# A change to a kernel

A Trainium2 kernel in raw Bass. Each change is traced through the code before it is run; then its result is given, and at the end why.

## The inputs

From the reference program:

~~~python
D_MODEL = 1024
BATCH = 1
SEQ = 256
DEPTH = 1
HEAD_DIM = 64
DA_HEADS = 8
DA_V_DIM = 2 * HEAD_DIM
NSA_HEADS = 16
NSA_GROUPS = 2
NSA_HPG = NSA_HEADS // NSA_GROUPS
CMP_BLOCK = 32
CMP_STRIDE = 16
CMP_HIDDEN = 256
SLC_BLOCK = 64
SLC_TOPN = 16
WIN = 512
Q_BLOCK = 128
SLC_Q_BLOCK = 64
D_FF = 2816
ROPE_THETA = 10000.0
EPS = 1e-6
NEG_INF = -1e30
FORCE_SCORE = 1e9
DA_QK_W = DA_HEADS * 2 * HEAD_DIM
DA_V_W = DA_HEADS * DA_V_DIM
NSA_Q_W = NSA_HEADS * HEAD_DIM
NSA_KV_W = NSA_GROUPS * HEAD_DIM
NSA_GATE_W = 3 * NSA_HEADS
IN_WIDTHS = (DA_QK_W, DA_QK_W, DA_V_W, NSA_Q_W) + (NSA_KV_W,) * 6 + (NSA_GATE_W, D_MODEL, D_MODEL)
D_IN = sum(IN_WIDTHS)
DEPTH_2 = 2
N_A_LAYERS = DEPTH_2 // 2
N_B_LAYERS = DEPTH_2 - N_A_LAYERS
CONV_WIDTH = 31
N_HEADS = 16
HEAD_DIM_2 = D_MODEL // N_HEADS
D_FF_2 = 4 * D_MODEL
D_PLE = 256
NEG_BIG = -1e30
_drawn_inputs = setup_inputs
def setup_inputs(seed=0):
    out = dict(first_inputs(seed))
    for name, value in second_inputs(seed + 1).items():
        if name != "x":
            out[name + "_2"] = value
    return out
def setup_inputs(seed=0):
    import zlib
    import numpy as np
    out = dict(_drawn_inputs(seed))
    spreads = {}
    factors = {'da_head_norm': 2.89,
     'cmp_pos': 3.552,
     'ffn2_norm': 3.022,
     'mix_norm_2': 3.41,
     'conv_b_pw1_2': 8.0,
     'conv_b_dw_2': 4.125,
     'conv_ln_g_2': 3.139,
     'conv_ln_b_2': 8.0,
     'conv_b_pw2_2': 2.698,
     'kv_norm_2': 5.931,
     'ple_norm_2': 8.0}
    for name, (base, spread) in spreads.items():
        noise = np.random.default_rng([zlib.crc32(name.encode()), seed]).standard_normal(out[name].shape)
        drawn = base * np.exp(spread * noise) if base else spread * noise
        out[name] = __import__('jax').numpy.asarray(drawn.astype(out[name].dtype))
    for name, factor in factors.items():
        out[name] = (out[name] * factor).astype(out[name].dtype)
    return out
~~~

## The kernel

This version passes the check below. Parts that the changes do not touch are left out, as marked.

~~~python
from contextlib import ExitStack
import numpy as np
import concourse.bass as bass
from concourse import mybir
F32 = mybir.dt.float32
F32R = mybir.dt.float32r
BF16 = mybir.dt.bfloat16
ALU = mybir.AluOpType
ACT = mybir.ActivationFunctionType
AX_X = mybir.AxisListType.X
P = 128
T = 256
TT = T // P
D = 1024
KD = D // P
F1 = 2816
F2 = 4096
CH = 512
RING = 4
# ... lines 20 to 24 left out
TAPS = 31
LAM_INIT = 0.2
# ... lines 27 to 32 left out
GAINS = ["ffn1_norm", "mix_norm", "ffn2_norm", "mix_norm_2.0", "mix_norm_2.1", "kv_norm_2", "ffn_norm_2.0",
         "ffn_norm_2.1", "ple_norm_2.0", "ple_norm_2.1", "conv_ln_g_2", "conv_ln_b_2", "conv_b_dw_2", "da_head_norm"]
GAIN = {n: i for i, n in enumerate(GAINS)}
def constants():
# ... lines 37 to 50 left out
    pos = (i[:, None] + P * np.arange(TT)[None, :]).astype(f)
# ... lines 52 to 62 left out
CONST_AT = constants()[1]
N_CONST = CONST_AT["causal"][0]
# ... lines 65 to 68 left out
def plan(W):
    def kview(w):
        return w.rearrange("(kt p) n -> p kt n", p=P)
    def layer(name, chunks):
# ... lines 73 to 81 left out
    def plain(w, n, k_units, width=CH, start=0, reader="dve"):
        v = kview(w)
        return [Chunk([(v, start + i * width)], width, k_units, reader) for i in range(n)]
# ... lines 85 to 115 left out
    for u, (c, _, _) in enumerate(units):
# ... lines 117 to 124 left out
T_GROUPS = [("norm0", 4), ("ffn1_up", 11), ("norm1", 4), ("y_da", 4), ("y_ns", 4), ("m", 4), ("norm2", 4),
            ("ffn2_up", 11), ("norm3", 4), ("norm4", 4), ("up0", 16), ("norm5", 4), ("emb0", 1), ("norm6", 4),
            ("norm6q", 4), ("y_fox", 4), ("norm7", 4), ("up1", 16), ("norm8", 4), ("emb1", 1)]
T_AT = {}
_n = 0
# ... lines 130 to 136 stand in the diff
for _name, _k in A_GROUPS:
    A_AT[_name] = _n
    _n += _k
ACT_PARTS = {"ffn1_up": 0, "ffn2_up": 11, "pw1": 22, "up0": 26, "up1": 34}
class Steps:
    def __init__(self, eng, sem):
        self.eng, self.sem, self.n, self.loop = eng, sem, 0, 0
    def done(self, ins):
        ins.then_inc(self.sem, 1)
        self.n += 1
        self.eng.wait_ge(self.sem, self.n + self.loop)
def block_kernel(nc, W, consts, out):
    layers, order, units = plan(W)
    with ExitStack() as ctx:
        sb = lambda n, s, d=F32: ctx.enter_context(nc.sbuf_tensor(n, s, d))
        sem = lambda n: ctx.enter_context(nc.semaphore(n))
        def scoped(*specs):
            with ExitStack() as c:
                return [c.enter_context(nc.sbuf_tensor(n, sh, d)) for n, sh, d in specs]
# ... lines 156 to 164 left out
        cst = sb("cst", [P, N_CONST])
        identb = sb("identb", [P, P], BF16)
        causalb = sb("causalb", [P, 2 * P], BF16)
        gcol = sb("gcol", [P, len(GAINS), KD])
        taps = sb("taps", [P, KD, TAPS])
# ... lines 170 to 173 left out
        pos = sb("pos", [P, 2, 16])
        lam = sb("lam", [P, 8])
# ... lines 176 to 217 left out
        sc = s[:].rearrange("p a b c -> p (a b c)")[:, 0:512].rearrange("p (t h n) -> p t h n", t=TT, h=HEADS)
        pc = xn[:].rearrange("p a b -> p (a b)")[:, 0:1024].rearrange("p (t h n) -> p t h n", t=TT, h=HEADS)
# ... lines 220 to 230 stand in the diff
        cos_x = s[:].rearrange("p a b c -> p (a b c)")[:, 1024:1152].rearrange("p (t d) -> p t d", t=TT)
        sin_x = s[:].rearrange("p a b c -> p (a b c)")[:, 1152:1280].rearrange("p (t d) -> p t d", t=TT)
        ps = ctx.enter_context(nc.psum_tensor("ps", [P, 8, CH], F32))
# ... lines 234 to 236 left out
        def const(name):
            o, w = CONST_AT[name]
            return cst[:, o:o + w]
        ident = const("ident")
# ... lines 241 to 254 left out
        tr_done = sem("tr_done")
        t_hi = sem("t_hi")
        t_lo = sem("t_lo")
        aux_tr = sem("aux_tr")
        aux_cp = sem("aux_cp")
        dve_step = sem("dve_step")
# ... lines 261 to 266 stand in the diff
        sum_dve = sem("sum_dve")
        sum_act = sem("sum_act")
        rstd_ready = sem("rstd_ready")
        xn_ready = sem("xn_ready")
        lam_sum = sem("lam_sum")
        lam_exp = sem("lam_exp")
# ... lines 273 to 328 left out
            return n, loops
        block = ctx.enter_context(nc.Block())
# ... lines 331 to 337 stand in the diff
                if u >= RING or i is not None:
                    sp.wait_ge(lo_ready, u + 1 + per * shift)
                for q, (v, col) in enumerate(c.cols):
                    dst = raw[:, u % RING, 0:nk * width(c)].rearrange("p (k h w) -> p k h w", k=nk, w=c.width)[:, :, q, :]
                    cols = slice(col, col + c.width) if i is None else bass.ds(col + step * i, c.width)
                    sp.dma_start(dst, v[:, k0:k0 + nk, cols]).then_inc((raw_a, raw_b)[q][u % RING], 16)
# ... lines 344 to 356 left out
            for h in range(2):
                sp.wait_ge(out_ready, h + 1)
                sp.dma_start(out.rearrange("b (t p) d -> p (b t) d", p=P)[:, :, h * CH:(h + 1) * CH],
                             x[:, :, h * CH:(h + 1) * CH]).then_inc(out_done, 16)
            sp.wait_ge(out_done, 32)
        def split_shape(u):
            c, _, nk = units[u]
            return slice(0, nk * width(c))
        NORM = {n: i for i, n in enumerate(["norm0", "norm1", "norm2", "fin0", "norm3", "norm4", "norm5", "norm6",
                                            "norm7", "norm8", "fin1"])}
        SRC = {n: i + 1 for i, n in enumerate(["y_da", "y_ns", "m", "y_fox"])}
        def half_ready(name, h):
# ... lines 369 to 375 stand in the diff
        ATT = {"da": 0, "ns": 8, "fox": 24}
        ATT_STEPS = {"da": 4, "ns": 8, "fox": 4}
# ... lines 378 to 380 left out
        TAP_BATCHES = [range(k, min(k + 8, TAPS)) for k in range(0, TAPS, 8)]
        @block.gpsimd
        def _(pool):
# ... lines 384 to 389 left out
            for k in range(2):
                g.memset(half[:, 8 + k:9 + k], -0.5).then_inc(read_dve, 1)
                g.memset(half[:, 10 + k:11 + k], -0.5).then_inc(read_act, 1)
                g.memset(half[:, 12 + k:13 + k], -0.5).then_inc(t_lo, 1)
            steps.done(g.memset(half[:, 14:32], -0.5))
            def rsqrt(n, name):
                pool.wait_ge(sum_dve, 2 * n + 2)
                pool.wait_ge(sum_act, 2 * n + 2)
                steps.done(g.tensor_tensor(out=mean[:, 2:4], in0=sums[:, 0:2], in1=sums[:, 2:4], op=ALU.add))
# ... lines 399 to 404 stand in the diff
                pool.dma_start(w2k[:, :, d_, :], w2[0].rearrange("(k p) d -> p k d", p=P)).then_inc(w2_in, 16)
            pool.dma_start(w2v[:], w2[1].rearrange("(k p) d -> p k d", p=P)).then_inc(w2_in, 16)
            rsqrt(NORM["norm1"], "norm1")
# ... lines 408 to 421 left out
            pool.dma_start(fin_gain, W["final_norm"].rearrange("(a d) -> a d", a=1).partition_broadcast(P)).then_inc(fin_in, 16)
            pool.wait_ge(read_dve, 2 + layers["ffn2_down"][1].nth_read)
            pool.dma_start(b_pw1[:], W["conv_b_pw1_2"].partition_broadcast(P)).then_inc(conv_in, 16)
            pool.dma_start(b_pw2[:], W["conv_b_pw2_2"].partition_broadcast(P)).then_inc(conv_in, 16)
            g.memset(ubuf[:, :, 0:TAPS - 1], 0.0).then_inc(zero_ready, 1)
            rsqrt(NORM["fin0"], "fin0")
            rsqrt(NORM["norm3"], "norm3")
            for ct in POOL_TILES:
                pool.wait_ge(aux_cp, A_AT["glu"] + ct // 2 + 1)
# ... lines 431 to 440 left out
            steps.done(g.tensor_tensor(out=stat[:, 1, :], in0=stat[:, 0, :], in1=half[:, 0:2], op=ALU.pow))
            g.tensor_tensor(out=diag_w[:, 0:2, :], in0=ident.unsqueeze(1).broadcast_to([P, TT, P]),
                            in1=stat[:, 1, :].unsqueeze(2).broadcast_to([P, TT, P]), op=ALU.mult).then_inc(std_ready, 1)
            rsqrt(NORM["norm4"], "norm4")
            pool.wait_ge(read_dve, 2 + layers["down0"][1].nth_read)
            pool.dma_start(emb[:], W["p_2"][0].rearrange("b (t p) d -> p (b t) d", p=P)).then_inc(emb_in, 16)
# ... lines 447 to 458 stand in the diff
            pool.wait_ge(read_dve, 2 + layers["down1"][1].nth_read)
            pool.dma_start(emb[:], W["p_2"][1].rearrange("b (t p) d -> p (b t) d", p=P)).then_inc(emb_in, 16)
            rsqrt(NORM["norm8"], "norm8")
            rsqrt(NORM["fin1"], "fin1")
# ... lines 463 to 488 stand in the diff
                turn = per // RING
                act.wait_ge(unit_used, u + 1 + per * k)
                act.wait_ge(raw_a[u % RING], 16 * (u // RING + 1) + 16 * turn * k)
                if len(c.cols) == 2:
                    act.wait_ge(raw_b[u % RING], 16 * c.second[u] + 16 * turn * k)
                n = split_shape(u)
                a.activation(w_hi[:, u % RING, n], raw[:, u % RING, n], ACT.Copy).then_inc(hi_ready, 1)
            def split_next(c, i=None, per=0):
                end = c.u0 + len(c.units)
                for u in range(end - len(c.units) + AHEAD, min(end + AHEAD, len(units))):
                    split(u, i, per)
            def chunk_done(c, i=None, per=0):
# ... lines 501 to 507 stand in the diff
                for j in groups:
                    t = T_AT[name] + j
# ... lines 510 to 516 left out
            def norm(name, gain, h):
                n = NORM[name]
                if gain:
                    hi_groups(name, hT_hi, gain, range(2 * h, 2 * h + 2))
                if n or h:
                    act.wait_ge(sum_act, 2 * n + h)
                act.wait_ge(*half_ready(name, h))
                a.activation(xn[:, 0, CH:2 * CH], x[:, 1, h * CH:(h + 1) * CH], ACT.Square,
# ... lines 525 to 533 stand in the diff
            def up(name, func, w):
                chunks = layers[name]
                n, loops = pairs(name, 1)
                groups = w // 256
                loops = (n - 2) // 2
                dst = gT_hi[:].rearrange("p k t -> p (k t)")
                def one(j, i=None):
# ... lines 541 to 544 left out
                    for t in range(TT):
                        ins = a.activation(s[:, c.index % 2, t, 0:w], ps[:, 2 * (c.index % 2) + t, 0:w], func,
                                           scale=rstd[:, t:t + 1])
# ... lines 548 to 566 left out
            def attention(kind):
                for tok in range(TT):
                    w = P * (tok + 1)
                    for q in range(ATT_STEPS[kind]):
# ... lines 571 to 574 left out
                        for b in range(2):
                            for m in range(2):
                                o = m * 2 + b if kind == "fox" else b * 2 + m
                                ins = a.activation(probs[:, st % 2, (2 * b + m) * T:(2 * b + m) * T + w],
                                                   ps[:, 2 * (st % 2) + b, m * w:m * w + w], ACT.Exp,
# ... lines 580 to 595 stand in the diff
            for c in layers["in_b"]:
                split_next(c)
            act.wait_ge(gl_ready, 1)
            a.activation(gates[:], gl[:], ACT.Sigmoid).then_inc(gates_ready, 1)
            for v, c in enumerate(layers["cmp"]):
                split_next(c)
# ... lines 602 to 604 left out
            a.activation(sc[:], sc[:], ACT.Exp).then_inc(cmp_exp, 1)
# ... lines 606 to 647 left out
            for n, ct in enumerate(PE_TILES):
                act.wait_ge(conv_pe, n + 1)
                a.activation(conv[:, ct], ps[:, n, 0:T], ACT.Identity,
                             bias=gcol[:, GAIN["conv_b_dw_2"], ct:ct + 1]).then_inc(conv_act, 1)
# ... lines 652 to 654 left out
            def silu(ct):
                if ct % 2 == 0:
                    act.wait_ge(normed, ct // 2 + 1)
                a.activation(conv[:, ct], conv[:, ct], ACT.Silu, scale=gcol[:, GAIN["conv_ln_g_2"], ct:ct + 1],
                             bias=gcol[:, GAIN["conv_ln_b_2"], ct:ct + 1]).then_inc(silu_done, 1)
# ... lines 660 to 666 left out
            def ffn_ple(i, n_b, n_c, gain_c):
                up(f"up{i}", ACT.Relu, 512)
                residual(f"down{i}", n_b, f"ple_norm_2.{i}")
                act.wait_ge(tr_done, T_AT[f"emb{i}"] + 1)
# ... lines 671 to 682 left out
            a.activation(fz[:, 2], fz[:, 1], ACT.Exp).then_inc(f_exp, 1)
# ... lines 684 to 694 left out
        def _(dve):
            v = nc.vector
            steps = Steps(dve, dve_step)
            def split(u, i=None, per=0):
                k = 0 if i is None else i
                dve.wait_ge(hi_ready, u + 1 + per * k)
                n = split_shape(u)
                v.tensor_tensor(w_lo[:, u % RING, n], raw[:, u % RING, n], w_hi[:, u % RING, n].bitcast(F32),
                                ALU.subtract).then_inc(lo_ready, 1)
            def split_next(c, i=None, per=0):
                end = c.u0 + len(c.units)
                for u in range(end - len(c.units) + AHEAD, min(end + AHEAD, len(units))):
                    split(u, i, per)
# ... lines 708 to 711 left out
            def lo_groups(name, hi, lo, gain=None, groups=range(4)):
                for j in groups:
# ... lines 714 to 721 left out
                    ins.then_inc(t_lo, 1)
            def norm(name, gain, h):
# ... lines 724 to 729 left out
                v.tensor_tensor_reduce(out=xn[:, 0, 0:CH], in0=x[:, 0, h * CH:(h + 1) * CH],
                                       in1=x[:, 0, h * CH:(h + 1) * CH], scale=1.0, scalar=0.0, op0=ALU.mult,
                                       op1=ALU.add, accum_out=sums[:, 2 * h:2 * h + 1]).then_inc(sum_dve, 1)
# ... lines 733 to 742 left out
            def up(name, w, off):
# ... lines 744 to 762 left out
                def lag(j, i=None):
                    for q in range(groups):
# ... lines 765 to 769 left out
                        v.tensor_tensor(lo[:, sl], psT[:, t % 2, :], hi[:, sl].bitcast(F32),
                                        ALU.subtract).then_inc(t_lo, 1)
                one(0)
                with dve.Fori(0, loops) as i:
                    one(1, i)
                    one(2, i)
# ... lines 776 to 784 stand in the diff
                    for t in range(TT):
                        ins = v.scalar_tensor_tensor(out=x[:, t, h * CH:(h + 1) * CH], in0=bank(c, t), scalar=scale,
                                                     in1=x[:, t, h * CH:(h + 1) * CH], op0=ALU.mult, op1=ALU.add)
                    ins.then_inc(read_dve, 1)
                norm(norm_name, gain, 1)
# ... lines 790 to 800 left out
            def aux(name, j=0):
                n = A_AT[name] + j
                dve.wait_ge(aux_tr, n + 1)
                return psT[:, n % 4, :]
            def copied(ins):
                ins.then_inc(aux_cp, 1)
            def copy_groups(name, first, dst, scale):
                for j in range(4):
# ... lines 809 to 841 stand in the diff
            steps.done(ins)
            mix_flat = mixbuf[:].rearrange("p a b c -> p (a b c)")
            in_a, in_b = layers["in_a"], layers["in_b"]
            before = steps.n
# ... lines 846 to 856 left out
            for j, c in enumerate(in_a[4:8]):
                split_next(c)
                chunk_done(c)
                dst = (v_da, v_da, qa, qa)[j]
# ... lines 861 to 909 left out
            copied(v.tensor_copy(ksT[:].rearrange("p g t -> p (g t)"), aux("kk", 0)))
            copied(v.tensor_copy(kwT[:].rearrange("p g t -> p (g t)"), aux("kk", 1)))
            dve.wait_ge(aux_cp, A_AT["raw_cmp"] + 2)
            for k in range(2):
                for g_ in range(2):
                    src = cin[k][:, g_, :].rearrange("p (n j) -> p j n", j=8)
# ... lines 916 to 921 left out
            v.tensor_tensor(blocks_lo[:], blk_full, blocks_hi[:].bitcast(F32), ALU.subtract).then_inc(blocks_ready, 1)
            copy_groups("q_cmp", 0, kT, QSCALE)
# ... lines 924 to 950 left out
            dve.wait_ge(aux_cp, A_AT["s_cmp"] + 1)
            scf = sc.rearrange("p t h n -> p (t h) n")
            steps.done(v.tensor_reduce(cstat[:, 0, :], scf, AX_X, ALU.max))
            v.tensor_tensor(scf, scf, cstat[:, 0, :].unsqueeze(2).broadcast_to([P, 32, 16]), ALU.subtract).then_inc(cmp_sub, 1)
# ... lines 955 to 973 left out
            def attention(kind, o_out):
# ... lines 975 to 979 left out
                def maxima(q):
                    st, tok, _, w = info(q)
# ... lines 982 to 985 left out
                def scale(q):
# ... lines 987 to 1022 left out
                for q in range(total + 4):
# ... lines 1024 to 1029 left out
                    done = q - 3
# ... lines 1031 to 1047 left out
            v.tensor_reduce(cstat[:, 0, 0:16], sqv.rearrange("p (h e) -> p h e", e=P), AX_X, ALU.add).then_inc(y_sum, 1)
# ... lines 1049 to 1091 left out
            def convolve(n):
                for ct, k in todo[:n]:
                    if k:
                        dve.wait_ge(dve_step, last_step[ct])
                        ins = v.scalar_tensor_tensor(out=conv[:, ct], in0=ubuf[:, ct, k:k + T],
                                                     scalar=taps[:, ct, k:k + 1], in1=conv[:, ct],
                                                     op0=ALU.mult, op1=ALU.add)
                    else:
                        dve.wait_ge(aux_cp, A_AT["glu"] + ct // 2 + 1)
                        ins = v.tensor_scalar(conv[:, ct], ubuf[:, ct, 0:T], taps[:, ct, 0:1],
                                              gcol[:, GAIN["conv_b_dw_2"], ct:ct + 1], ALU.mult, ALU.add)
                    if k < TAPS - 1:
                        ins.then_inc(dve_step, 1)
                        steps.n += 1
                        last_step[ct] = steps.n
                    else:
                        ins.then_inc(conv_dve, 1)
                del todo[:n]
            for j, c in enumerate(chunks):
                split_next(c)
                chunk_done(c)
                for t in range(TT):
                    ins = v.scalar_tensor_tensor(out=s[:, c.index % 2, t, :].rearrange("p (h n) -> p h n", h=2),
                                                 in0=bank(c, t).rearrange("p (h n) -> p h n", h=2),
                                                 scalar=rstd[:, t:t + 1], in1=bp[:, :, 256 * j:256 * j + 256],
                                                 op0=ALU.mult, op1=ALU.add)
                ins.then_inc(read_dve, 1)
                dve.wait_ge(act_part, ACT_PARTS["pw1"] + j + 1)
                for t in range(TT):
                    ins = v.tensor_tensor(s[:, c.index % 2, t, 0:256], s[:, c.index % 2, t, 0:256],
# ... lines 1122 to 1132 stand in the diff
                cp = conv[:, 2 * q:2 * q + 2]
                v.tensor_tensor(cp, cp, ps[:, 2, 0:T].unsqueeze(1).broadcast_to([P, 2, T]),
                                ALU.subtract).then_inc(centred, 1)
            for t in range(TT):
                ins = v.tensor_tensor(x[:, t, :], x[:, t, :], b_pw2[:], ALU.add)
# ... lines 1138 to 1140 left out
            v.tensor_scalar(stat[:, 0, :], ps[:, 3, 0:TT], EPS, None, ALU.add).then_inc(std_ready, 1)
            dve.wait_ge(std_spread, 1)
            dve.wait_ge(dve_step, steps.n)
            for q in range(KD // 2):
                cp = conv[:, 2 * q:2 * q + 2]
                v.tensor_tensor(cp, cp, ps[:, 2, 0:T].unsqueeze(1).broadcast_to([P, 2, T]), ALU.mult).then_inc(normed, 1)
            for ct in range(KD):
                dve.wait_ge(cT_hi, ct + 1)
                v.tensor_tensor(hT_lo[:, ct, :], conv[:, ct], hT_hi[:, ct, :].bitcast(F32), ALU.subtract).then_inc(cT_lo, 1)
            residual("pw2", 1.0, "norm4", "ffn_norm_2.0")
            def ffn_ple(i, n_b, n_c, gain_c):
                up(f"up{i}", 512, 0)
                residual(f"down{i}", 1.0, n_b, f"ple_norm_2.{i}")
                dve.wait_ge(t_hi, T_AT[f"emb{i}"] + 1)
                v.tensor_tensor(eT_lo[:].rearrange("p k t -> p (k t)"), psT[:, 0, :],
                                eT_hi[:].rearrange("p k t -> p (k t)").bitcast(F32), ALU.subtract).then_inc(t_lo, 1)
# ... lines 1157 to 1175 left out
            for j, c in enumerate(layers["kv"]):
                split_next(c)
                chunk_done(c)
                dst = (kf, kf, vf, vf)[j]
# ... lines 1180 to 1194 left out
            steps.done(v.tensor_scalar(fz[:, 0], fz[:, 0], 0.0, None, ALU.min))
            lo_groups("norm6q", hT_hi, hT_lo, "mix_norm_2.1")
            dve.wait_ge(f_ln, 1)
            for d_ in range(3):
# ... lines 1199 to 1206 stand in the diff
                    dve.wait_ge(zero_ready, 2)
                    v.tensor_copy(bias_l[0:16, :], cum[0:16, :])
                    for h in range(4):
# ... lines 1210 to 1215 stand in the diff
                ins.then_inc(read_dve, 1)
            dve.wait_ge(read_dve, 2 + layers["q"][1].nth_read)
# ... lines 1218 to 1233 left out
        def _(pe):
            t_ = nc.tensor
# ... lines 1236 to 1265 left out
            g_hi, g_lo = tokens(gT_hi, 1), tokens(gT_lo, 0)
            y_hi, y_lo = tokens(yT_hi, 1), tokens(yT_lo, 0)
            def need_groups(name):
                return lambda kt: pe.wait_ge(t_lo, 2 + T_AT[name] + kt // 2 + 1)
            def transposes(name, src, src_count):
                if src_count:
                    pe.wait_ge(xn_ready, src_count)
                if T_AT[name]:
                    pe.wait_ge(t_lo, 2 + T_AT[name])
# ... lines 1275 to 1281 left out
            def norm_t(name, h):
                if h == 0 and T_AT[name]:
                    pe.wait_ge(t_lo, 2 + T_AT[name])
                pe.wait_ge(*half_ready(name, h))
                for j in (2 * h, 2 * h + 1):
                    for k in range(2):
                        for t in range(TT):
                            kt = 2 * j + k
# ... lines 1290 to 1299 stand in the diff
                        before = (len(c.units) - (1 if len(c.units) < 4 else 2), lambda: norm_t(norm_out, 0))
                    products(c, lhs_hi, lhs_lo, need=need if j == 0 else None, before=before)
            def paired(name, lhs_hi, lhs_lo, need=None, norm_in=None):
# ... lines 1303 to 1316 left out
            def up(name, w, norm_name):
# ... lines 1318 to 1321 left out
                def tr(j, i=None):
# ... lines 1323 to 1325 left out
                    for q in range(groups):
                        t0 = T_AT[name] + j * groups + q
                        pe.wait_ge(t_lo, t0 + 1 + k_ * groups)
# ... lines 1329 to 1333 left out
                need = need_groups(norm_name)
# ... lines 1335 to 1343 left out
                    one(1, i)
                    one(2, i)
# ... lines 1346 to 1354 stand in the diff
                    pe.wait_ge(aux_cp, n - 3)
                return psT[:, n % 4, :]
            def aux_groups(name, first, src):
                for j in range(4):
                    b = aux_bank(name, first + j)
                    for k in range(2):
                        for t in range(TT):
# ... lines 1362 to 1384 stand in the diff
            for k in range(2):
                b = aux_bank("raw_cmp", k)
                for g_ in range(2):
                    for t in range(TT):
                        ins = t_.transpose(b[:, (g_ * TT + t) * P:(g_ * TT + t + 1) * P],
                                           kvd[:, t, k, g_].rearrange("p u d -> p (u d)"), ident)
                ins.then_inc(aux_tr, 1)
            for k in range(2):
# ... lines 1393 to 1397 left out
                ins.then_inc(aux_tr, 1)
            aux_groups("q_cmp", 0, lambda kt, t: qa[:, t, kt * P:(kt + 1) * P])
# ... lines 1400 to 1410 left out
            ins.then_inc(aux_tr, 1)
            pe.wait_ge(aux_cp, A_AT["hidden_cmp"] + 1)
# ... lines 1413 to 1417 left out
            ins.then_inc(aux_tr, 1)
# ... lines 1419 to 1423 left out
            ins.then_inc(aux_tr, 1)
            pe.wait_ge(aux_cp, A_AT["vc"] + 1)
# ... lines 1426 to 1431 left out
            ins.then_inc(aux_tr, 1)
            pe.wait_ge(cmp_p, 1)
            for t in range(TT):
# ... lines 1435 to 1438 left out
                ins.then_inc(aux_tr, 1)
# ... lines 1440 to 1510 left out
            pe.wait_ge(aux_cp, A_AT["qk_da"] + 8)
# ... lines 1512 to 1517 left out
            pe.wait_ge(aux_cp, A_AT["q_ns"] + 4)
# ... lines 1519 to 1534 left out
            def turn_glu(j):
# ... lines 1536 to 1542 left out
                ins.then_inc(aux_tr, 1)
# ... lines 1544 to 1549 left out
            for n, ct in enumerate(PE_TILES):
                pe.wait_ge(aux_cp, A_AT["glu"] + ct // 2 + 1)
# ... lines 1552 to 1561 left out
            for n, (sem_, count, ct) in enumerate(ready):
# ... lines 1563 to 1577 left out
            plain("pw2", h_hi, h_lo, lambda kt: pe.wait_ge(cT_lo, kt + 2), norm_out="norm4")
            def ffn_ple(i, n_a, n_b, n_c):
# ... lines 1580 to 1582 left out
                def turn_embedding():
                    pe.wait_ge(emb_in, 16 * (i + 1))
                    pe.wait_ge(t_lo, 2 + t0)
# ... lines 1586 to 1591 left out
                for j, c in enumerate(layers[f"ple{i}"]):
                    banks_free(c)
                    if c.reader == "act":
                        if j == 0:
                            before = (1, lambda: norm_t(n_b, 1))
                        else:
                            before = (1, lambda: norm_t(n_c, 0)) if n_c else None
# ... lines 1599 to 1601 left out
                    else:
                        products(c, e_hi, e_lo, need=lambda kt: pe.wait_ge(t_lo, 2 + t0 + 1))
# ... lines 1604 to 1607 left out
            def cumulate_and_turn_k():
                pe.wait_ge(lf_ready, 1)
                pe.wait_ge(t_lo, 2 + T_AT["norm6q"] + 4)
                b = aux_bank("cum")
                t_.matmul(b[0:48, 0:T], lfd[:, 0].rearrange("p u h -> p (u h)"), tri[:, P:3 * P], start=True, stop=False)
                t_.matmul(b[0:48, 0:T], lfd[:, 1].rearrange("p u h -> p (u h)"), tri[:, 0:2 * P], start=False,
                          stop=True).then_inc(aux_tr, 1)
                pe.wait_ge(read_dve, 2 + layers["kv"][1].nth_read)
                aux_groups("k_fox", 0, lambda kt, t: kf[:, t, kt * P:(kt + 1) * P])
            for j, c in enumerate(layers["q"]):
                banks_free(c)
                products(c, h_hi, h_lo, need=need_groups("norm6q") if j == 0 else None,
                         before=(0, cumulate_and_turn_k) if j == 1 else None)
# ... lines 1621 to 1636 left out
def kernel(**inputs):
# ... lines 1638 to 1649 left out
    consts = nc.dram_tensor("in_constants_dram", table.shape, _mybir.dt.from_np(table.dtype), kind="ExternalInput").ap()
# ... lines 1651 to 1654 left out
~~~

## The check

Each version is built for the chip and then run in the instruction-level simulator with its race detector on. The run must end, and the outputs must be finite and agree with the reference within bounds. A version can fail by a data race, a semaphore race, a deadlock, NaN or inf, wrong values, a read of memory that it has not written, or a refusal by the build. The simulator fills memory that was never written with NaN and refuses most reads of bytes that still belong to an earlier tile. The race detector takes semaphore waits and drains, with what follows from them, as order. Queue order serves between TensorE's matmuls and transposes, except in the row-tile case below; on another engine it does not order a compute instruction's write after an earlier compute instruction's read, whatever the distance. It also counts as data races, when nothing orders them, two engines on one PSUM bank and 32-partition quadrant, reads included; two matmuls from different row tiles of one tiling mode into one bank and quadrant; and two Pool instructions in which different Q7 cores both read or both write the same 16 partitions, the cores being counted from each operand's start partition. A wait on an engine's compute instruction covers its earlier compute instructions. Most reads of SBUF or PSUM bytes last written under another tensor's name are refused, padding included.

## Change 1, to the kernel above

~~~diff
--- before.py
+++ after.py
@@ -130,7 +130,7 @@
 for _name, _k in T_GROUPS:
     T_AT[_name] = _n
     _n += _k
-A_GROUPS = [("const", 4), ("raw_cmp", 2), ("kk", 2), ("q_cmp", 4), ("hidden_cmp", 1), ("kc", 1), ("vc", 1), ("s_cmp", 1),
+A_GROUPS = [("gain0", 1), ("const", 4), ("raw_cmp", 2), ("kk", 2), ("q_cmp", 4), ("hidden_cmp", 1), ("kc", 1), ("vc", 1), ("s_cmp", 1),
             ("p_cmp", 2), ("qk_da", 8), ("q_ns", 4), ("glu", 4), ("cum", 1), ("k_fox", 4), ("q_fox", 4)]
 A_AT = {}
 _n = 0
@@ -220,11 +220,13 @@
         kvd = xn[:].rearrange("p t (v g u d) -> p t v g u d", v=4, g=2, u=2)
         probs = s[:].rearrange("p a b c -> p a (b c)")
         probsT = xn
-        rows_g = s[:].rearrange("p a b c -> p (a b c)")[:, 1024:1152]
-        rows_w = s[:].rearrange("p a b c -> p (a b c)")[:, 0:1024]
-        lam_in = s[:].rearrange("p a b c -> p (a b c)")[:, 1536:1792].rearrange("p (a d) -> p a d", a=4)
-        causal_in = s[:].rearrange("p a b c -> p (a b c)")[:, 1408:1536]
-        rows_p = s[:].rearrange("p a b c -> p (a b c)")[:, 1152:1408]
+        rows_f = s[:].rearrange("p a b c -> p (a b c)")[:, 0:P]
+        _, const_rows = scoped(("before_const_rows", [P, (F2 + F1) // P * T], F32), ("const_rows", [P, 2 * D], F32))
+        rows_w = const_rows[:, 0:1024]
+        rows_g = const_rows[:, 1024:1152]
+        rows_p = const_rows[:, 1152:1408]
+        causal_in = const_rows[:, 1408:1536]
+        lam_in = const_rows[:, 1536:1792].rearrange("p (a d) -> p a d", a=4)
         cin = [s[:].rearrange("p a b c -> p (a b c)")[:, 1536 + 256 * k:1792 + 256 * k].rearrange("p (g m) -> p g m", g=2)
                for k in range(2)]
         fin_gain = xn[:, 1, :]
@@ -261,6 +263,8 @@
         pool_step = sem("pool_step")
         act_step = sem("act_step")
         x_in = sem("x_in")
+        x_in1 = sem("x_in1")
+        const_first = sem("const_first")
         const_in = sem("const_in")
         consts_ready = sem("consts_ready")
         x_half = sem("x_half")
@@ -331,7 +335,7 @@
         @block.sync
         def _(sp):
             xv = W["x"].rearrange("b (t p) d -> p (b t) d", p=P)
-            sp.dma_start(x[:], xv).then_inc(x_in, 16)
+            sp.dma_start(x[:, :, 0:CH], xv[:, :, 0:CH]).then_inc(x_in, 16)
             def load(u, i=None, step=0, per=0, turns=0):
                 c, k0, nk = units[u]
                 shift = 0 if i is None else i
@@ -369,7 +373,7 @@
             after = {"norm1": "ffn1_down", "norm2": "out", "fin0": "ffn2_down", "norm4": "pw2", "norm5": "down0",
                      "norm7": "o", "norm8": "down1"}
             if name == "norm0":
-                return x_in, 16
+                return (x_in, x_in1)[h], 16
             if name in after:
                 return read_dve, 2 + layers[after[name]][h].nth_read
             return x_half, {"norm3": 0, "norm6": 2, "fin1": 4}[name] + h + 1
@@ -399,6 +403,25 @@
                 steps.done(g.tensor_scalar(mean[:, 0:2], mean[:, 2:4], 1.0 / D, EPS, ALU.mult, ALU.add))
                 g.tensor_tensor(out=rstd[:, 0:2], in0=mean[:, 0:2], in1=half[:, 0:2], op=ALU.pow).then_inc(rstd_ready, 1)
             rsqrt(NORM["norm0"], "norm0")
+            loads = [(causal_in, consts[:, N_CONST:N_CONST + P])]
+            for i, n in enumerate(GAINS):
+                base, _, layer = n.partition(".")
+                src = W[base]
+                src = src[int(layer)] if layer else src
+                if base == "da_head_norm":
+                    src = src[0]
+                elif len(src.shape) == 2:
+                    src = src[0].rearrange("(a d) -> a d", d=P)
+                else:
+                    src = src.rearrange("(a d) -> a d", d=P)
+                loads.append((rows_g[KD * i:KD * i + KD, :], src))
+            loads.append((rows_w[0:TAPS, :], W["conv_w_dw_2"][0]))
+            for k in range(2):
+                loads.append((rows_p[0:16, k * P:(k + 1) * P], W["cmp_pos"][0, k].rearrange("(j h) d -> j (h d)", h=2)))
+            loads.append((lam_in, W["da_lambda"].rearrange("a b c -> a (b c)").partition_broadcast(P)
+                          .rearrange("q p (b c) -> q (p b) c", b=4)))
+            for dst, src in loads:
+                pool.dma_start(dst, src).then_inc(const_in, 16)
             pool.wait_ge(read_dve, 2 + layers["ffn1_down"][1].nth_read)
             w2 = W["cmp_w2"][0]
             for d_ in range(2):
@@ -447,12 +470,12 @@
             rsqrt(NORM["norm5"], "norm5")
             pool.wait_ge(x_half, 4)
             pool.dma_start(b_f[:], W["b_f_2"].rearrange("(a d) -> a d", a=1).partition_broadcast(P)).then_inc(bf_in, 16)
+            rsqrt(NORM["norm6"], "norm6")
             steps.done(g.memset(bias_r[:], 0.0))
             steps.done(g.memset(bias_l[:], 0.0))
             steps.done(g.memset(bias_l[32:48], -1.0))
             g.tensor_copy(bias_r[0:16], const("onehot_1")[0:16].unsqueeze(2).broadcast_to([16, HEADS, T])).then_inc(zero_ready, 1)
             pool.wait_ge(zero_ready, 2)
-            rsqrt(NORM["norm6"], "norm6")
             pool.wait_ge(read_dve, 2 + layers["o"][1].nth_read)
             pool.dma_start(fin_gain, W["final_norm_2"].rearrange("(a d) -> a d", a=1).partition_broadcast(P)).then_inc(fin_in, 16)
             rsqrt(NORM["norm7"], "norm7")
@@ -463,26 +486,9 @@
         @block.scalar
         def _(act):
             a = nc.scalar
-            loads = [(cst[:], consts[:, 0:N_CONST]), (causal_in, consts[:, N_CONST:N_CONST + P])]
-            for i, n in enumerate(GAINS):
-                base, _, layer = n.partition(".")
-                src = W[base]
-                src = src[int(layer)] if layer else src
-                if base == "da_head_norm":
-                    src = src[0]
-                elif len(src.shape) == 2:
-                    src = src[0].rearrange("(a d) -> a d", d=P)
-                else:
-                    src = src.rearrange("(a d) -> a d", d=P)
-                loads.append((rows_g[KD * i:KD * i + KD, :], src))
-            loads.append((rows_w[0:TAPS, :], W["conv_w_dw_2"][0]))
-            for k in range(2):
-                loads.append((rows_p[0:16, k * P:(k + 1) * P], W["cmp_pos"][0, k].rearrange("(j h) d -> j (h d)", h=2)))
-            loads.append((lam_in, W["da_lambda"].rearrange("a b c -> a (b c)").partition_broadcast(P)
-                          .rearrange("q p (b c) -> q (p b) c", b=4)))
-            for dst, src in loads:
-                act.dma_start(dst, src).then_inc(const_in, 16)
-            n_const = 16 * len(loads)
+            act.dma_start(cst[:], consts[:, 0:N_CONST]).then_inc(const_first, 16)
+            act.dma_start(rows_f[0:KD, :], W["ffn1_norm"][0].rearrange("(a d) -> a d", d=P)).then_inc(const_first, 16)
+            act.dma_start(x[:, :, CH:D], W["x"].rearrange("b (t p) d -> p (b t) d", p=P)[:, :, CH:D]).then_inc(x_in1, 16)
             def split(u, i=None, per=0):
                 c, _, _ = units[u]
                 k = 0 if i is None else i
@@ -501,7 +507,6 @@
                 act.wait_ge(unit_used, RING + c.u0 + len(c.units) + (per * i if i is not None else 0))
             def hi_group(t, dst, scale=1.0, bank=None, i=None, per=0, ordered=True):
                 k = 0 if i is None else per * i
-                act.wait_ge(consts_ready, 1)
                 act.wait_ge(tr_done, t + 1 + k)
                 return a.activation(dst, bank, ACT.Copy, scale=scale)
             def hi_groups(name, dst, gain=None, groups=range(4)):
@@ -525,9 +530,11 @@
                              accum_out=sums[:, 2 * h + 1:2 * h + 2]).then_inc(sum_act, 1)
                 if h == 1 and gain:
                     act.wait_ge(rstd_ready, n + 1)
-            def residual(name, norm_name, gain):
+            def residual(name, norm_name, gain, between=None):
                 for h, c in enumerate(layers[name]):
                     split_next(c)
+                    if h == 0 and between:
+                        between()
                     if h == 1:
                         norm(norm_name, gain, 0)
                 norm(norm_name, gain, 1)
@@ -580,16 +587,16 @@
                                                    bias=negmax[:, st % 2, 2 * b + m:2 * b + m + 1],
                                                    accum_out=rowsum[:, st % 8, o:o + 1])
                         ins.then_inc(exp_done, 1)
-            split(0)
-            split(1)
-            act.wait_ge(lam_sum, 1)
-            a.activation(lam[:, 2:4], lam[:, 0:2], ACT.Exp).then_inc(lam_exp, 1)
-            act.wait_ge(x_in, 16)
-            act.wait_ge(consts_ready, 1)
+            act.wait_ge(aux_cp, 1)
             for h in range(2):
                 norm("norm0", "ffn1_norm", h)
+                split(h)
             up("ffn1_up", ACT.Silu, 256)
-            residual("ffn1_down", "norm1", "mix_norm")
+            def lambda_exp():
+                act.wait_ge(lam_sum, 1)
+                a.activation(lam[:, 2:4], lam[:, 0:2], ACT.Exp).then_inc(lam_exp, 1)
+                act.wait_ge(consts_ready, 1)
+            residual("ffn1_down", "norm1", "mix_norm", lambda_exp)
             with act.Fori(0, 4) as i:
                 for c in layers["in_a"][0:2]:
                     split_next(c, i, 4)
@@ -776,9 +783,11 @@
                 for j in range(1 + 2 * loops, n):
                     one(j)
                 lag(n - 1)
-            def residual(name, scale, norm_name, gain):
+            def residual(name, scale, norm_name, gain, between=None):
                 for h, c in enumerate(layers[name]):
                     split_next(c)
+                    if h == 0 and between:
+                        between()
                     if h == 1:
                         norm(norm_name, gain, 0)
                     chunk_done(c)
@@ -809,33 +818,33 @@
                     b = aux(name, first + j)
                     copied(v.tensor_scalar(dst[:, 2 * j:2 * j + 2, :], b.rearrange("p (k t) -> p k t", k=2), scale,
                                            None, ALU.mult))
-            n_const = 16 * (len(GAINS) + 6)
-            dve.wait_ge(const_in, n_const)
-            v.tensor_copy(identb[:], ident)
-            v.memset(causalb[:, 0:P], 0.0)
-            v.tensor_copy(causalb[:, P:2 * P], causal_in)
-            lp = lam_in.rearrange("p (a b) c -> p a b c", a=2)
-            steps.done(v.tensor_tensor(lam_in[:, 0:4:2, :], lp[:, :, 0, :], lp[:, :, 1, :], ALU.mult))
-            v.tensor_reduce(lam[:, 0:2], lam_in[:, 0:4:2, :], AX_X, ALU.add).then_inc(lam_sum, 1)
-            b = aux("const", 0)
-            copied(v.tensor_copy(gcol[:].rearrange("p g k -> p (g k)"), b[:, 0:KD * len(GAINS)]))
-            for h in range(2):
-                b = aux("const", 1 + h)
-                copied(v.tensor_copy(taps[:, 4 * h:4 * h + 4, :],
-                                     b[:, 0:4 * P].rearrange("p (k w) -> p k w", k=4)[:, :, 0:TAPS]))
-            copied(v.tensor_copy(pos[:].rearrange("p k j -> p (k j)"), aux("const", 3)[:, 0:32]))
-            dve.wait_ge(aux_cp, 4)
-            g_da = gcol[:, GAIN["da_head_norm"], :]
-            steps.done(v.tensor_scalar(g_da, g_da, 1.0 - LAM_INIT, None, ALU.mult))
-            dve.wait_ge(lam_exp, 1)
-            steps.done(v.tensor_tensor(lam[:, 5:6], lam[:, 3:4], lam[:, 2:3], ALU.subtract))
-            v.tensor_scalar(lam[:, 4:5], lam[:, 5:6], -LAM_INIT, None, ALU.add).then_inc(consts_ready, 1)
-            split(0)
-            split(1)
+            copied(v.tensor_copy(gcol[:, 0, :], aux("gain0")[:, 0:KD]))
+            dve.wait_ge(aux_cp, 1)
             for h in range(2):
                 norm("norm0", "ffn1_norm", h)
+                split(h)
             up("ffn1_up", 256, 256)
-            residual("ffn1_down", 0.5, "norm1", "mix_norm")
+            def constants_in():
+                dve.wait_ge(const_in, 16 * (len(GAINS) + 5))
+                v.tensor_copy(identb[:], ident)
+                v.memset(causalb[:, 0:P], 0.0)
+                v.tensor_copy(causalb[:, P:2 * P], causal_in)
+                lp = lam_in.rearrange("p (a b) c -> p a b c", a=2)
+                steps.done(v.tensor_tensor(lam_in[:, 0:4:2, :], lp[:, :, 0, :], lp[:, :, 1, :], ALU.mult))
+                v.tensor_reduce(lam[:, 0:2], lam_in[:, 0:4:2, :], AX_X, ALU.add).then_inc(lam_sum, 1)
+                copied(v.tensor_copy(gcol[:, 1:, :].rearrange("p g k -> p (g k)"), aux("const", 0)[:, KD:KD * len(GAINS)]))
+                for h in range(2):
+                    b = aux("const", 1 + h)
+                    copied(v.tensor_copy(taps[:, 4 * h:4 * h + 4, :],
+                                         b[:, 0:4 * P].rearrange("p (k w) -> p k w", k=4)[:, :, 0:TAPS]))
+                copied(v.tensor_copy(pos[:].rearrange("p k j -> p (k j)"), aux("const", 3)[:, 0:32]))
+                dve.wait_ge(aux_cp, A_AT["const"] + 4)
+                g_da = gcol[:, GAIN["da_head_norm"], :]
+                steps.done(v.tensor_scalar(g_da, g_da, 1.0 - LAM_INIT, None, ALU.mult))
+                dve.wait_ge(lam_exp, 1)
+                steps.done(v.tensor_tensor(lam[:, 5:6], lam[:, 3:4], lam[:, 2:3], ALU.subtract))
+                v.tensor_scalar(lam[:, 4:5], lam[:, 5:6], -LAM_INIT, None, ALU.add).then_inc(consts_ready, 1)
+            residual("ffn1_down", 0.5, "norm1", "mix_norm", constants_in)
             for t in range(TT):
                 v.tensor_scalar(cos_x[:, t, :], cos[:, t, :], rstd[:, t:t + 1], None, ALU.mult)
                 ins = v.tensor_scalar(sin_x[:, t, :], sin[:, t, :], rstd[:, t:t + 1], None, ALU.mult)
@@ -1122,11 +1131,11 @@
                                           s[:, c.index % 2, t, 256:512], ALU.mult)
                 ins.then_inc(g_ready, 1)
                 if j:
-                    convolve(9)
+                    convolve(4)
                 copied(v.tensor_copy(ubuf[:, 2 * j:2 * j + 2, TAPS - 1:TAPS - 1 + T],
                                      aux("glu", j).rearrange("p (k t) -> p k t", k=2)))
                 if j < 3:
-                    convolve(9)
+                    convolve(4)
             convolve(len(todo))
             dve.wait_ge(mean_done, 1)
             for q in range(KD // 2):
@@ -1199,8 +1208,9 @@
                 ins = v.tensor_tensor(lfd[:, :, d_, :], fz[:, 0], fz[:, 3], ALU.subtract)
             ins.then_inc(lf_ready, 1)
             for n, c in enumerate(layers["q"]):
-                split_next(c)
-                if n == 1:
+                if n == 0:
+                    split_next(c)
+                else:
                     copied(v.tensor_copy(cum[:], aux("cum")[0:48, 0:T]))
                     copy_groups("k_fox", 0, kTf, 1.0)
                     dve.wait_ge(aux_cp, A_AT["cum"] + 1)
@@ -1210,6 +1220,7 @@
                         v.tensor_tensor(bias_r[32:48, 4 * h:4 * h + 4], cum[32:48, :].unsqueeze(1).broadcast_to([16, 4, T]),
                                         const("onehot_c")[32:48, 4 * h:4 * h + 4].unsqueeze(2).broadcast_to([16, 4, T]),
                                         ALU.mult).then_inc(bias_rows, 1)
+                    split_next(c)
                 chunk_done(c)
                 for t in range(TT):
                     ins = v.tensor_scalar(qf[:, t, n * CH:(n + 1) * CH], bank(c, t), rstd[:, t:t + 1], None, ALU.mult)
@@ -1290,10 +1301,12 @@
                             ins = t_.transpose(psT[:, j, (k * TT + t) * P:(k * TT + t + 1) * P],
                                                x[:, t, kt * P:(kt + 1) * P], ident)
                     ins.then_inc(tr_done, 1)
-            def plain(name, lhs_hi, lhs_lo, need, norm_in=None, norm_out=None):
+            def plain(name, lhs_hi, lhs_lo, need, norm_in=None, norm_out=None, between=None):
                 for j, c in enumerate(layers[name]):
                     banks_free(c)
                     before = None
+                    if j == 0 and between:
+                        before = (3, between)
                     if j == 0 and norm_in:
                         before = (1, lambda: norm_t(norm_in, 1))
                     if j == len(layers[name]) - 1 and norm_out:
@@ -1346,9 +1359,9 @@
                 for j in range(1 + 2 * loops, n):
                     one(j)
                 tr(n - 1)
-            def down(name, up_name, norm_out):
+            def down(name, up_name, norm_out, between=None):
                 need = lambda kt: pe.wait_ge(t_lo, 2 + T_AT[up_name] + kt // 2 + 1)
-                plain(name, g_hi, g_lo, need, norm_out=norm_out)
+                plain(name, g_hi, g_lo, need, norm_out=norm_out, between=between)
             def aux_bank(name, j=0):
                 n = A_AT[name] + j
                 if n >= 4:
@@ -1362,23 +1375,26 @@
                             ins = t_.transpose(b[:, (k * TT + t) * P:(k * TT + t + 1) * P], src(2 * j + k, t), ident)
                     ins.then_inc(aux_tr, 1)
             pe.wait_ge(pool_step, 1)
-            pe.wait_ge(const_in, 16 * (len(GAINS) + 6))
-            n_g = KD * len(GAINS)
-            t_.transpose(aux_bank("const")[:, 0:n_g], rows_g[0:n_g, :], ident[0:n_g, 0:n_g]).then_inc(aux_tr, 1)
-            for h in range(2):
-                b = aux_bank("const", 1 + h)
-                for k in range(4):
-                    kt = 4 * h + k
-                    ins = t_.transpose(b[:, k * P:k * P + TAPS], rows_w[0:TAPS, kt * P:(kt + 1) * P], ident[0:TAPS, 0:TAPS])
+            pe.wait_ge(const_first, 32)
+            t_.transpose(aux_bank("gain0")[:, 0:KD], rows_f[0:KD, :], ident[0:KD, 0:KD]).then_inc(aux_tr, 1)
+            def turn_constants():
+                pe.wait_ge(const_in, 16 * (len(GAINS) + 5))
+                pe.wait_ge(t_lo, 2 + T_AT["ffn1_up"] + 11)
+                n_g = KD * len(GAINS)
+                t_.transpose(aux_bank("const")[:, 0:n_g], rows_g[0:n_g, :], ident[0:n_g, 0:n_g]).then_inc(aux_tr, 1)
+                for h in range(2):
+                    b = aux_bank("const", 1 + h)
+                    for k in range(4):
+                        kt = 4 * h + k
+                        ins = t_.transpose(b[:, k * P:k * P + TAPS], rows_w[0:TAPS, kt * P:(kt + 1) * P], ident[0:TAPS, 0:TAPS])
+                    ins.then_inc(aux_tr, 1)
+                b = aux_bank("const", 3)
+                for k in range(2):
+                    ins = t_.transpose(b[:, 16 * k:16 * k + 16], rows_p[0:16, k * P:(k + 1) * P], ident[0:16, 0:16])
                 ins.then_inc(aux_tr, 1)
-            b = aux_bank("const", 3)
-            for k in range(2):
-                ins = t_.transpose(b[:, 16 * k:16 * k + 16], rows_p[0:16, k * P:(k + 1) * P], ident[0:16, 0:16])
-            ins.then_inc(aux_tr, 1)
-            pe.wait_ge(aux_cp, 4)
             norm_t("norm0", 0)
             up("ffn1_up", 256, "norm0")
-            down("ffn1_down", "ffn1_up", "norm1")
+            down("ffn1_down", "ffn1_up", "norm1", turn_constants)
             paired("in_a", h_hi, h_lo, need_groups("norm1"), "norm1")
             plain("in_b", h_hi, h_lo, None)
             pe.wait_ge(kv_ready, 1)
~~~

### Trace

1. The diff, in order:
   - `A_GROUPS` gains `("gain0", 1)` in front, so each later `A_AT` rises by one and each aux bank `n % 4` moves by one.
   - `rows_f` is a view of `s`. The other constant rows move from `s` to a new tensor `const_rows`, placed after `before_const_rows`.
   - Semaphores `x_in1` and `const_first` are added. The SP load of `x` covers only columns 0:512, and `half_ready("norm0", h)` picks `x_in` or `x_in1`.
   - Pool issues the constant loads after `rsqrt` of norm0.
   - Pool runs norm6's `rsqrt` before the bias memsets.
   - ACT issues three DMAs, and `hi_group` loses its `consts_ready` wait.
   - ACT and DVE `residual` take `between`, which carries `lambda_exp` and `constants_in`. Norm0 is interleaved with `split(h)`.
   - `convolve(9)` becomes `convolve(4)`, and the second q chunk's `split_next` moves behind the bias work.
   - PE `plain` and `down` take `between`. The const transposes become `turn_constants`, a `gain0` transpose is added, and `pe.wait_ge(aux_cp, 4)` disappears.

2. Aux numbering. `gain0` is 0, const is 1..4, raw_cmp 5..6, kk 7..8, glu 31..34, cum 35. The printed waits are written through `A_AT` or `n - 3`, and the literal in DVE's `dve.wait_ge(aux_cp, 4)` becomes `A_AT["const"] + 4` = 5. `aux_bank` waits only for `n >= 4`, so numbers 0 to 3 take banks 0 to 3 with no wait of their own. This matters for step 9.

3. `const_rows`. The pad is 6912 // 128 * 256 = 13824 fp32 (55296 bytes), and 2048 fp32 follow. The views end at 1792, so they fit. All its bytes are written and read under one name: 112 rows of `rows_g`, 31 of `rows_w`, 16 of `rows_p`, and full `causal_in` and `lam_in`. What else lies at those addresses is in left-out lines; the 54 = 32 + 22 k-tiles suggest the space past ffn1's 22 tiles, but the printed text does not settle it.

4. Load counts. Pool's list holds 1 + 14 + 1 + 2 + 1 = 19 DMAs, and both waits ask for 16 * (14 + 5) = 304. The full total is needed, so no partial completion satisfies them. `const_first` receives two DMAs and PE waits for 32, the full total. `cst` has left `const_in`; does DVE's later read of `ident` still have an order? DVE earlier waited for `aux_tr` 1 through `aux("gain0")`, and that transpose follows PE's `const_first` wait, so it does.

5. The split `x`. DVE and ACT `norm` handle columns `h * CH` onward, and ACT and PE wait `half_ready(name, h)`. Each half has its own semaphore and a wait of 16. DVE's own wait stands in left-out lines. Nothing printed contradicts the scheme.

6. Gains. DVE writes `gcol[:, 0, :]` with `copied`, raising `aux_cp` to 1; ACT waits `aux_cp` 1 before norm0, so the removed `consts_ready` wait is replaced for ffn1's gain. For `mix_norm`, `lambda_exp` waits `consts_ready` at h = 0, before `norm("norm1", ..., 0)`. ACT's later overwrite of `s`, which holds `rows_f`, follows the same `aux_cp` wait, and that copy follows the PE read.

7. Could the `between` calls deadlock? PE runs `turn_constants` before unit 3 of the first ffn1_down chunk, needing Pool's loads and `t_lo` = 2 + 4 + 11 = 17. DVE has issued that chunk's `split_next` before `constants_in`, and ACT has too before `lambda_exp`. DVE gives `lam_sum`, ACT answers `lam_exp`, and DVE gives `consts_ready`; no cycle appears. The `t_lo` wait also frees banks 1, 2, 3 of norm0 and ffn1_up, and const 3 at n = 4 waits `aux_cp` 1.

8. The smaller moves. `convolve(4)` only shifts work to `convolve(len(todo))`, since `del todo[:n]` keeps the order. Pool's norm6 `rsqrt` needs sums that do not use `bias_l` or `bias_r`. The q reorder delays the second chunk's split behind `cum`, and `before=(0, cumulate_and_turn_k)` puts PE's cum work ahead of that chunk's products; PE's waits inside it ask for `lf_ready`, `t_lo` and the kv read, none of them from that split.

9. The removed PE wait. Before, PE stood at `pe.wait_ge(aux_cp, 4)` between the const transposes and `norm_t("norm0", 0)`. Now the sequence is
   `t_.transpose(aux_bank("gain0")[:, 0:KD], ...).then_inc(aux_tr, 1)`, then the definition of `turn_constants`, then `norm_t("norm0", 0)`.
   `aux_bank("gain0")` is `psT[:, 0, :]`. In `norm_t` with h = 0, `T_AT["norm0"]` is 0, so the `t_lo` wait is skipped; the only wait is `half_ready("norm0", 0)` = (`x_in`, 16), raised by the SP DMA alone. The first transpose has j = 0, k = 0, t = 0 and writes `psT[:, 0, 0:128]` on all 128 partitions.
   DVE meanwhile runs `v.tensor_copy(gcol[:, 0, :], aux("gain0")[:, 0:KD])`, reading `psT[:, 0, 0:8]` after `aux_tr` 1.

10. Does anything order that write after the read? A wait by PE on `aux_cp` 1 would, but the next printed ones come far later. ACT waits `aux_cp` 1, but PE's first norm0 transposes wait on nothing of ACT's. `x_in` carries no DVE event. The waits `pool_step` 1 and `const_first` 32 precede the copy. TensorE's queue order protects PE against itself, not DVE's read. So PE may overwrite columns 0:8 before or during the copy. Even disjoint columns would conflict: the Trainium skill's PSUM page says two engines touching one bank and quadrant at once raise a collision and must be semaphore-guarded by bank and quadrant.

11. Forecast. The missing PE order between the `gain0` copy and norm0's first transpose exists on every schedule, at the kernel's start, and on the very same bytes. The unordered pair should be flagged before any wrong gain reaches an output. The unprinted placement of `const_rows` ranks below it as an open point. A data race is expected.

Verdict before the run: it fails with a data race (chance of passing: 4 in 100).

### Result

The version failed with a data race.

~~~text
PsumBankConflict: PSUM bank conflict (core 0): DVE READ(ps) and the earlier PE WRITE(ps) both use PSUM bank 4, partitions 0-31, and nothing orders them: the earlier instruction is PE instruction #5 and engine DVE is only synchronized with PE instructions through #1.
Prior Instruction I-4570 :  PE Matmult out=[dt.float32@ps_set+2432:[[4096, 128], [1, 128]]] in=[dt.float32@cst_set:[[992, 128], [1, 128]], dt.float32@x_set+1152:[[2048, 128], [1, 128]]] start_tensor_calc=True stop_tensor_calc=True is_transpose=True tile_size=(128, 128) tile_position=(0, 0)  update:S[tr_done]++1
Current Instruction I-2554 : DVE TensorCopy wait:S[aux_tr]>=1 out=[dt.float32@gcol_set:[[112, 128], [1, 8]]] in=[dt.float32@ps_set+2048:[[4096, 128], [1, 8]]]  update:S[aux_cp]++1
~~~

## Trying a fix

Steps 9 and 10 found this. DVE's `gcol` copy (`aux_tr` >= 1) reads `ps` bank 4, or `psT[:, 0]`; PE instruction #5, a norm0 transpose updating `tr_done`, writes it. DVE knows PE only through #1. PE needs `aux_cp` 1 before norm0.

~~~diff
--- before.py
+++ after.py
@@ -1393,4 +1393,5 @@
                     ins = t_.transpose(b[:, 16 * k:16 * k + 16], rows_p[0:16, k * P:(k + 1) * P], ident[0:16, 0:16])
                 ins.then_inc(aux_tr, 1)
+            pe.wait_ge(aux_cp, 1)
             norm_t("norm0", 0)
             up("ffn1_up", 256, "norm0")
~~~

The copy itself raises `aux_cp` to 1, so every norm0 transpose then follows its read; the copy needs only the transpose already issued, so no cycle arises. The later const banks are covered by `t_lo` 17 and, before norm1, by ffn1_down's first `read_dve`. The remaining risk is a fault hidden so far: the unprinted neighbours of `const_rows`, or the shifted aux banks in left-out lines. Chance of passing: 84 in 100.

The patched version passed the check.

The run confirms that one PE wait on `aux_cp` 1 closes the reported pair and that no further fault shows in the simulator; the patched version was not run on a chip. The patch cures the fault. It gives up the overlap of norm0's first transposes with DVE's gain copy and keeps the rest of the change. Placing `gain0` in a bank that norm0 does not use first would move the first conflicting write to norm0's second half, which PE's earlier `t_lo` waits already put behind the copy.

## Why change 1 failed

The Trainium skill's PSUM page gives the rule: two engines on one bank and quadrant need an order, whatever the columns. Before the change, `pe.wait_ge(aux_cp, 4)` between the constant transposes and `norm_t` supplied it. That page measures such a pair raising `PSUM_COLLISION` with wrong reads, and the first transpose overwrites columns 0:8 itself, so a chip is exposed to harm as well (not run).

The trace in hindsight. Steps 9 and 10 decided it, with the right cause. The message names the fourth norm0 transpose, `k` = 1 and `t` = 1: its output starts at 2432, which is column 384 of bank 4, so it writes columns 384:512 and shares no column with the copy's 0:8. It is the disjoint case that step 10 raises; the first transpose, which does share bytes with the copy, lacks the same order.

Step 8 is false in "PE's waits inside it ask for `lf_ready`, `t_lo` and the kv read": `aux_bank` adds `aux_cp` waits of 32 for `cum` (number 35) and 33 to 36 for `k_fox` (36 to 39). The 36 needs the `cum` copy, which DVE issues before the moved `split_next`, so no cycle follows.

Step 2 is too broad in "The printed waits are written through `A_AT` or `n - 3`": the change also adds the literal waits `act.wait_ge(aux_cp, 1)` and `dve.wait_ge(aux_cp, 1)`, which fit `gain0` as number 0.

Step 3 is false in "All its bytes are written": the views cover 1792 of 2048 columns, and several only some rows.

The placement of `const_rows` and DVE's wait in `norm` rested on left-out lines. The patched version keeps both and passes, which settles them for the simulator only.

To carry over. When a change drops a PE wait on another engine's reads of PSUM, check that each later TensorE write is still ordered, directly or through another engine, after every such read of the same bank and quadrant, even where the columns differ.
